# A change to a kernel

A Trainium2 kernel in raw Bass. Each change is traced through the code before it is run; then its result is given, and at the end why.

## The inputs

From the reference program:

~~~python
D_MODEL = 1024
BATCH = 1
SEQ = 256
DEPTH = 2
RET_HEAD_DIM = 128
RET_WIDTH = D_MODEL // 2
RET_HEADS = RET_WIDTH // RET_HEAD_DIM
HGRN_HEAD_DIM = 128
HGRN_WIDTH = D_MODEL - RET_WIDTH
HGRN_HEADS = HGRN_WIDTH // HGRN_HEAD_DIM
MIX_WIDTH = RET_WIDTH + HGRN_WIDTH
IN_WIDTHS = [RET_WIDTH] * 4 + [HGRN_WIDTH] * 5
IN_COLS = sum(IN_WIDTHS)
RET_CHUNK = 128
HGRN_CHUNK = 64
ROPE_BASE = 10000.0
N_EXPERTS = 16
CAPACITY_FACTOR = 2
EXPERT_FF = 1024
NORM_EPS = 1e-6
GRID_W = 64
CTX_LEN = 256
N_MIXERS = 2
N_POOL_GROUPS = 4
POOL_WINDOWS = (2, 4, 8, 16)
POOL_GROUP_DIM = D_MODEL // N_POOL_GROUPS
HEAD_DIM = 128
N_Q_HEADS = D_MODEL // HEAD_DIM
N_KV_HEADS = 2
Q_PER_KV = N_Q_HEADS // N_KV_HEADS
QKV_DIM = (N_Q_HEADS + 2 * N_KV_HEADS) * HEAD_DIM
ROPE_THETA = 10000.0
Q_BLOCK = 128
D_FF = 4 * D_MODEL
N_MOD = 6
EPS = 1e-6
N_POOL_LAYERS = (DEPTH + 1) // 2
N_ATTN_LAYERS = DEPTH // 2
_drawn_inputs = setup_inputs
def setup_inputs(seed=0):
    out = dict(first_inputs(seed))
    for name, value in second_inputs(seed + 1).items():
        if name != "x":
            out[name + "_2"] = value
    return out
def setup_inputs(seed=0):
    import zlib
    import numpy as np
    out = dict(_drawn_inputs(seed))
    spreads = {}
    factors = {'ret_norm_g': 3.622,
     'hgrn_norm_g': 3.33,
     'lower_bounds': 7.72,
     'norm2_g': 2.814,
     'final_norm_g': 2.946,
     'g_mix_pre_2': 3.313,
     'g_mlp_post_2': 2.847,
     'g_q_2': 8.0,
     'g_k_2': 8.0,
     'g_mix_post_2': 5.041,
     'pool_scale_2': 2.768}
    for name, (base, spread) in spreads.items():
        noise = np.random.default_rng([zlib.crc32(name.encode()), seed]).standard_normal(out[name].shape)
        drawn = base * np.exp(spread * noise) if base else spread * noise
        out[name] = __import__('jax').numpy.asarray(drawn.astype(out[name].dtype))
    for name, factor in factors.items():
        out[name] = (out[name] * factor).astype(out[name].dtype)
    return out
~~~

## The kernel

This version passes the check below. Parts that the changes do not touch are left out, as marked.

~~~python
import itertools
from contextlib import ExitStack
import numpy as np
import concourse.bass as bass
from concourse import mybir
ALU = mybir.AluOpType
ACT = mybir.ActivationFunctionType
F32 = mybir.dt.float32
F32R = mybir.dt.float32r
BF16 = mybir.dt.bfloat16
U8 = mybir.dt.uint8
U32 = mybir.dt.uint32
AX = mybir.AxisListType
P = 128
D = 1024
KC = D // P
S = 256
NT = S // P
DEPTH = 2
H4 = 4
W4 = H4 * P
IN_COLS = 9 * W4
NEXP = 16
CAP = 2 * S // NEXP
FF = 1024
DFF = 4096
NMOD = 6
NQ, NKV = 8, 2
# ... lines 29 to 36 left out
RING1 = 7
RING2 = 4
LATE = RING1 + 2
EARLY = RING1 + 3
# ... lines 41 to 43 left out
for _name, _w in (("norm1_g", 16), ("norm2_g", 16), ("ret_g", 8), ("hgrn_g", 8), ("lower", 8),
                  ("b_ada", 96), ("g_mix_pre", 16), ("g_mix_post", 16), ("g_mlp_pre", 16),
                  ("g_mlp_post", 16), ("c", 8), ("c_ctx", 8)):
# ... lines 47 to 66 stand in the diff
ROWS = GROUP * CAP
SPREADS = ((0, 0, GROUP, 6), (0, GROUP, NEXP, 7), (1, 0, NEXP, 6))
# ... lines 69 to 75 left out
def build_program(nc, x, cols, w_in, w_out, w_router, w_gate, w_up, w_down, final_g, ctx_x, w_ada,
# ... lines 77 to 81 left out
    def place(name, shape, dtype=F32, where=None):
        size = int(np.prod(shape[1:])) * (1 if dtype == U8 else 2 if dtype == BF16 else 4)
        offset = at[0] if where is None else here[where]
        here[name] = offset
        if where is None:
            at[0] += (size + 31) // 32 * 32
        return nc.alloc_sbuf_tensor_at(name, list(shape), dtype, offset=offset)
    ring = place("ring", [P, RING1, SLOT])
    ident_all = place("consts_sb", [P, NCONST])
# ... lines 91 to 104 stand in the diff
    first_at = at[0]
    xs = place("xs", [P, NT, D])
# ... lines 107 to 125 left out
    ada_s = place("ada_rows", [P, 512])
# ... lines 127 to 152 left out
    logit = place("logit", [P, NT, NEXP])
# ... lines 154 to 179 left out
    ada_t = place("ada_rows_2", [P, 512], where="ctx_gate_row")
# ... lines 181 to 236 left out
    psum = [es.enter_context(nc.psum_tensor(f"bank{i}", [P, 512], F32)) for i in range(8)]
    sems = {}
    def S_(name):
        if name not in sems:
            sems[name] = es.enter_context(nc.semaphore(name))
        return sems[name]
    landed = [S_(f"landed{i}") for i in range(RING1 + 4)]
    weights_used = S_("weights_used")
    bank_full = [S_(f"bank_full{i}") for i in range(8)]
    bank_free = [S_(f"bank_free{i}") for i in range(8)]
    def C(name, i=None, n=1):
        a, b = COLS[name]
        return col[:, a:b] if i is None else col[:, a + i:a + i + n]
    def K(name):
        a, b = CONSTS[name]
        return ident_all[:, a:b]
    ident = K("ident")
    items, free_at, count = {}, {}, [0, [0] * (RING1 + 4), [0] * (RING1 + 4)]
    def item(name, slot, dmas):
        count[1][slot] += 16 * dmas
        items[name] = (slot, count[0], count[1][slot])
        free_at[name] = count[2][slot]
        count[0] += 1
        count[2][slot] = count[0]
    rounded_free = []
# ... lines 262 to 286 stand in the diff
                    item(("moe", layer, e, n + part), slot, 2 if (e, n) == (0, 0) else 1)
# ... lines 288 to 296 left out
    for layer in range(DEPTH):
# ... lines 298 to 305 left out
    def wait_landed(pe, name):
        slot, _, value = items[name]
        pe.wait_ge(landed[slot], value)
        return slot_of(slot)
    def slot_of(slot):
        if slot in (LATE, EARLY):
# ... lines 312 to 317 left out
    def take(pe, name, bank, readers=1):
        if frees[bank]:
            pe.wait_ge(bank_free[bank], frees[bank])
        frees[bank] += readers
        read_by[name] = (bank_free[bank], frees[bank])
        where_is[name] = (bank, None, None)
        return psum[bank]
    def fill(ins, name):
        bank = where_is[name][0]
        filled[bank] += 1
        where_is[name] = (bank, bank_full[bank], filled[bank])
        ins.then_inc(bank_full[bank], 1)
    def fill_and_release(ins, name, item_name):
        where_is[name] = (where_is[name][0], weights_used, items[item_name][1] + 1)
        ins.then_inc(weights_used, 1)
    def full(eng, name):
        bank, sem, value = where_is[name]
        eng.wait_ge(sem, value)
        return psum[bank]
    def freed(eng, name):
        eng.wait_ge(*read_by[name])
# ... lines 339 to 344 left out
        slot, part = split_item(l, j)[0], slice(half * SLOT // 2, (half + 1) * SLOT // 2)
# ... lines 346 to 358 left out
        def then_inc(self, sem, n, value=None):
            self.ins.then_inc(sem, n)
            self.totals[id(sem)] = self.totals.get(id(sem), 0) + n
            self.mine = (sem, value or self.totals[id(sem)])
# ... lines 363 to 370 left out
    FORWARD, BACKWARD = 1, 0
# ... lines 372 to 385 left out
    def _(pe):
        mm, turn = nc.tensor.matmul, nc.tensor.transpose
        turned = [None]
        def transposes(tag, src, ready, first=4):
            for t in range(NT):
                ready(t)
                for b in range(4):
                    bank = (first + b) % 8
# ... lines 394 to 410 left out
        def product(ps, left, right, first, last):
            (lh, ll), (rh, rl) = left, right
# ... lines 413 to 440 stand in the diff
            transposes(("x1", l), lambda t: xs[:, t, :], xs_ready)
            proj_bank = [0]
            def take_proj(name, readers=1):
                b = proj_bank[0]
                proj_bank[0] = (b + 1) % 4
                return take(pe, name, b, readers)
# ... lines 447 to 491 left out
            def turn_ret(i):
# ... lines 493 to 499 stand in the diff
                            ins = turn(ps[:, at_:at_ + P], rot[:, i, t, head * P:(head + 1) * P],
                                       ident)
                    fill(ins, name)
            def ret_scores():
                for i in range(2):
                    for pair in range(2):
# ... lines 506 to 512 stand in the diff
                    fill(ins, name)
# ... lines 514 to 526 left out
            def hgrn_level(lv):
                pe.wait_ge(S_("level_ready"), len(WIDTHS) * l + lv + 1)
                kd, qd = kdec[:, lv % 2, :, :], (qeven, qodd)[lv % 2]
                for i in range(2):
                    name = ("level", l, lv, i)
                    ps = take(pe, name, 4 + i)
                    for j in range(H4):
                        if WIDTHS[lv] < P:
                            head, key, query = 2 * i + j // 2, j % 2, j % 2
                        else:
                            head, key, query = j, i, 1 - i
# ... lines 538 to 570 left out
            next_level, early_done = [0], [0]
# ... lines 572 to 589 stand in the diff
                    if kind == HFF:
                        turn_ret(0)
                    elif kind == HFB:
                        turn_ret(1)
# ... lines 594 to 599 stand in the diff
                        ret_out()
# ... lines 601 to 608 stand in the diff
                    for b in (2 * half, 2 * half + 1):
                        name = (("mix", l), b)
                        ps = take(pe, name, 4 + b) if t == 0 else psum[4 + b]
                        for c in (2 * b, 2 * b + 1):
                            at_ = (c % 2) * S + t * P
                            ins = turn(ps[:, at_:at_ + P], xs[:, t, c * P:(c + 1) * P], ident)
# ... lines 615 to 621 stand in the diff
                    freed(pe, ("w_out", l, n, t))
# ... lines 623 to 642 left out
            names = [("w_out", l, 0, t) for t in range(NT)]
# ... lines 644 to 657 stand in the diff
                if t == NT - 1:
                    fill_and_release(ins, name, ("w_out", l, 1))
# ... lines 660 to 676 stand in the diff
                what, first, end, bank = SPREADS[part]
                ps = take(pe, name, bank)
# ... lines 679 to 711 left out
            def gate_and_up(e):
# ... lines 713 to 718 left out
                for n in ((0, 1) if e == 0 else ()):
                    w = wait_landed(pe, ("moe", l, e, n)).rearrange(
# ... lines 721 to 965 left out
        def mlp(l):
# ... lines 967 to 979 left out
            with pe.Fori(0, 4) as i:
                for b in range(2):
                    wh, wl = parts(b, KC)
                    for pair in range(2):
# ... lines 984 to 987 left out
                        for c in X_ORDER:
# ... lines 989 to 992 left out
                            for j in (2 * pair, 2 * pair + 1):
# ... lines 994 to 1000 left out
                                elif c == X_ORDER[-1]:
                                    ins.then_inc(weights_used, 1)
                wait_banks(range(2, 6))
                for b in range(2):
# ... lines 1005 to 1007 left out
                    for t in range(tiles):
                        for half in range(2):
                            k = (b * tiles + t) * 2 + half
                            pe.wait_ge(S_("out_added"), i * (4 * tiles) + (base_o + k + 5))
                            for c in range(4):
                                row = slice(t * P, (t + 1) * P)
# ... lines 1014 to 1017 left out
                            if (t, half) == (tiles - 1, 1):
                                ins.then_inc(weights_used, 1)
# ... lines 1020 to 1027 stand in the diff
        for t in range(NT):
            xs2_ready(t)
        for c in range(KC):
            name = ("pool_d", c // 2)
            ps = take(pe, name, 4 + c // 2) if c % 2 == 0 else ps
            some = ps[:, (c % 2) * S:(c % 2 + 1) * S]
# ... lines 1034 to 1081 left out
        def turn_keys():
            pe.wait_ge(S_("k_rot_ready"), NT)
            ps = take(pe, "kT", 0)
            for g in range(NKV):
                for t in range(NT):
# ... lines 1087 to 1093 stand in the diff
        post_rows("rows_mix1", 4)
        for t in range(NT):
# ... lines 1096 to 1113 left out
        for pair in range(2):
            turn_queries(pair, 2 + pair)
        for pair in range(2):
# ... lines 1117 to 1160 left out
        for t in range(NT):
            for n in range(2):
# ... lines 1163 to 1171 left out
                if t == NT - 1:
                    fill_and_release(ins, name, it)
                else:
# ... lines 1175 to 1182 stand in the diff
        mlp(1)
    @block.scalar
    def _(act):
# ... lines 1186 to 1222 left out
        def high_item(l, j, halves=range(2)):
# ... lines 1224 to 1226 left out
            if before:
                act.wait_ge(weights_used, before)
# ... lines 1229 to 1237 left out
        act.wait_ge(S_("ones_ready"), 1)
        root_table()
        act.wait_ge(S_("cols"), 16)
        def exp_and_silu():
# ... lines 1242 to 1250 stand in the diff
            def ready(t):
# ... lines 1252 to 1257 left out
        for l in range(DEPTH):
# ... lines 1259 to 1309 left out
            for t in range(2):
                name = ("same", l, t)
                ps = full(act, name)
                free(f(AD[:, 4 * t:4 * t + 4, :], ps[:, :].rearrange("p (a t) -> p a t", a=4),
# ... lines 1314 to 1320 stand in the diff
                        name = ("proj", l, kind, t)
# ... lines 1322 to 1324 left out
                        if (kind, t) == (HG, NT - 1):
# ... lines 1326 to 1329 left out
                            for i in range(2):
                                name = ("level", l, len(LEVELS), i)
                                ps = full(act, name)
# ... lines 1333 to 1340 stand in the diff
                                ps = full(act, ("ret_o", l, i))
                                f(sq[:, i, :], ps[:, :], ACT.Square).then_inc(
                                    S_("ret_sq_ready"), 1)
                        if t and kind != HG:
                            high_item(l, following[kind])
            def mix_gain(c):
                return C("ret_g", H4 * l + c) if c < H4 else C("hgrn_g", H4 * l + c - H4)
            high_chunks(("mix", l), mix_gain, (0, 1))
            for t in range(NT):
                name = ("hgrn_o", l, t)
                ps = full(act, name)
                step(f(kdec[:, t, 0:2, :].rearrange("p a n -> p (a n)"), ps[:, :],
                       ACT.Square, accum_out=ssq[:, t:t + 1]))
                f(std[:, t:t + 1], ssq[:, t:t + 1], ACT.Sqrt, bias=eps[:, :],
# ... lines 1355 to 1362 stand in the diff
            def odd_rows(t):
# ... lines 1364 to 1371 left out
            for t in range(NT):
                norm_stats(1, lambda _, t=t: out_ready(t), lambda _, t=t: h[:, t, :],
# ... lines 1374 to 1387 stand in the diff
                           accum_out=ssq[:, 2 + t:3 + t]))
                f(std[:, 2:4], ssq[:, 2:4], ACT.Sqrt, bias=eps[:, :],
# ... lines 1390 to 1521 left out
        def mlp_high(l, i, n, quarters, used=None):
            slot, number, value = items[("mlp", l, n % 4)]
            shift = n // 4
            if 0 in quarters:
                act.wait_ge(landed[slot], per_item * (i + shift) + value)
                act.wait_ge(weights_used, used or 4 * (i + shift) + (number - 1))
# ... lines 1528 to 1532 left out
        def mlp(l):
            T, base_h, base_i = S, hid_done[l], mlp_base[l]
            def relus(i, b, units):
                for j in units:
                    if j < 3:
                        act.wait_ge(S_("hidden_full"), 6 * i + (24 * l + 3 * b + j + 1))
                    else:
                        act.wait_ge(weights_used, 4 * i + (base_i + b + 1))
# ... lines 1541 to 1555 left out
        def high_modulated(tag, l, ready=lambda b: None):
            for b in (1, 3):
                ready(b)
                ps = full(act, (tag, b))
                for c in (2 * b, 2 * b + 1):
                    at_ = (c % 2) * S
                    step(f(x_full[:, c, :], ps[:, at_:at_ + S], ACT.Identity,
                           scale=mod_gain[:, l, 1, 0, c:c + 1],
                           bias=mods[:, l, 3 * KC + c, 0:1]))
                part = slice(2 * b, 2 * b + 2)
# ... lines 1566 to 1572 stand in the diff
            mlp_high(0, 0, 0, ((0, 1, 2), (3,))[t], items[("mix2", 0, 0)][1])
# ... lines 1574 to 1578 left out
        mlp(0)
# ... lines 1580 to 1586 stand in the diff
        for t in range(NT):
# ... lines 1588 to 1612 left out
        for pair in range(2):
# ... lines 1614 to 1632 left out
        first_high(1)
# ... lines 1634 to 1644 stand in the diff
            post_norm(t, 1)
    @block.vector
    def _(dve):
# ... lines 1648 to 1650 left out
        tt, ts, stt = turn(v.tensor_tensor), turn(v.tensor_scalar), turn(v.scalar_tensor_tensor)
# ... lines 1652 to 1681 left out
        def split_chunks(tag, gain, after=lambda b: None, banks=range(4)):
# ... lines 1683 to 1694 left out
        def ada_bias(tag, batch):
            ps = full(dve, tag)
            runs = []
            for k, (layer, n) in enumerate(batch):
                if runs and runs[-1][0] == layer and runs[-1][1] + runs[-1][3] == n:
# ... lines 1700 to 1710 stand in the diff
        def gains(layer, which, pre):
# ... lines 1712 to 1738 left out
        for l in range(DEPTH):
# ... lines 1740 to 1796 left out
            def widen(lv):
# ... lines 1798 to 1801 left out
                late, early = (split(hf[:, FORWARD, :, :])[:, :, 1, m - 1:m],
# ... lines 1803 to 1832 left out
            for kind in PROJECTIONS[5:]:
# ... lines 1834 to 1838 left out
                if kind == HG:
                    low_item(OUT_0)
                    for t in range(NT):
                        expect("ret_sq_ready")
                        reduce(rstat[:, 0, t, :], sq[:, t, :].rearrange("p (h d) -> p h d", h=H4),
                               AX.X, ALU.add).then_inc(S_("ret_sum_ready"), 1)
# ... lines 1845 to 1850 left out
                    for t in range(NT):
                        tt(xs[:, t, 0:W4].rearrange("p (h d) -> p h d", h=H4),
# ... lines 1853 to 1859 stand in the diff
            for t in range(NT):
# ... lines 1861 to 1912 left out
            for r in range(CAP // 8):
# ... lines 1914 to 1916 left out
                tick(top8_at(topi[:, part], top[:, part], a))
# ... lines 1918 to 1924 stand in the diff
                tt(spread[:, what, first:end, :],
                   src[:, :].unsqueeze(1).broadcast_to([NEXP, end - first, CAP]),
                   delta[:, first:end, :], ALU.mult).then_inc(S_("spread_ready"), 1)
# ... lines 1928 to 1964 left out
            def add_sums(g, t):
                for half in range(2):
                    name = ("sum", l, g, t, half)
# ... lines 1968 to 1975 stand in the diff
                normalise(NT, lambda t: cx[:, t, :], lambda t: cxn[:, t, :], "ctx_rows_ready",
# ... lines 1977 to 1981 left out
            def ctx_add(i):
# ... lines 1983 to 1986 left out
                for t in range(NT):
                    tick(stt(cy[:, t, :], cy[:, t, :], rinv[:, 2 + t:3 + t], crow[:, :],
                             ALU.mult, ALU.mult))
                    tt(cx[:, t, :], cx[:, t, :], cy[:, t, :],
                       ALU.add).then_inc(S_("ctx_x_ready"), 1)
            def ctx_step(e):
# ... lines 1993 to 2001 left out
                elif (l, e) == (1, 14):
                    for t in range(NT):
                        freed(dve, ("ckv", t))
                    reduce(ckst[:, 0, :], cksq[:, :, :].rearrange("p t (h d) -> p (t h) d", h=NKV),
                           AX.X, ALU.add).then_inc(S_("ctx_k_sum_ready"), 1)
# ... lines 2007 to 2009 left out
                    for t in range(NT):
                        rows_ = ckk[:, t, :].rearrange("p (h d) -> p h d", h=NKV)
# ... lines 2012 to 2074 left out
        for half in range(2):
# ... lines 2076 to 2279 left out
        ps = full(dve, "kT")
# ... lines 2281 to 2318 left out
        for half in range(2):
            part = slice(half * 512, (half + 1) * 512)
            stt(x4[:, 1, part], gated_sum[:, part], rinv[:, 1:2], x4[:, 1, part], ALU.mult,
                ALU.add).then_inc(S_(("last_half_ready", "x4_ready")[half]), 1)
    @block.gpsimd
    def _(pool):
        g = nc.gpsimd
# ... lines 2326 to 2338 stand in the diff
            turn.tick()
            turn(g.tensor_tensor)(cdg[:, :, :], ident.unsqueeze(1).broadcast_to([P, KC, P]),
                                  cgate[:, :].unsqueeze(2).broadcast_to([P, KC, P]),
                                  ALU.mult).then_inc(S_("ctx_diag_ready"), 1)
        tt = turn(g.tensor_tensor)
# ... lines 2344 to 2366 left out
        for half in range(2):
            freed(pool, ("pool_scale", half))
        slot, _, value = items[("mix2", 0, 0)]
# ... lines 2370 to 2373 left out
        for half in range(2):
            some = w[:, 2 * half:2 * half + 2, :, :]
            tt(some, some, scale[:, 2 * half:2 * half + 2, :].unsqueeze(2)
               .broadcast_to([P, 2, 2, 256]), ALU.mult).then_inc(S_("pool_w_ready"), 1)
# ... lines 2378 to 2384 stand in the diff
        diagonal(1, 1, 0, "g_mlp_post")
# ... lines 2386 to 2388 left out
    def _(sp):
        for t in range(NT):
            sp.dma_start(h[:, t, :], x[t * P:(t + 1) * P, :]).then_inc(
                S_(("x_landed", "x_landed_1")[t]), 16)
        def load(name, sources, view):
            slot = items[name][0]
            if free_at[name]:
                sp.wait_ge(weights_used, free_at[name])
            for out_, src in zip(view(slot_of(slot)), sources):
                sp.dma_start(out_, src).then_inc(landed[slot], 16)
# ... lines 2399 to 2404 left out
        for l in range(DEPTH):
            def early(name):
                what, owner, n = name
                if what == "mix":
                    kind = PROJECTIONS[n]
                    src = w_in[l, :, kind * 512:(kind + 1) * 512]
                else:
                    src = (w_ada if what == "ada" else w_out)[owner, :, n * 512:(n + 1) * 512]
                if name == ("mix", l, 0):
                    halves = src.rearrange("(a c p) n -> a p c n", a=2, p=P)
                    if free_at[name]:
                        sp.wait_ge(weights_used, free_at[name])
                    whole = eight(slot_of(items[name][0]))[0]
                    sp.dma_start(whole[:, 0:4, :], halves[0]).then_inc(S_("first_landed"), 16)
                    sp.dma_start(whole[:, 4:8, :], halves[1]).then_inc(landed[items[name][0]], 16)
                else:
                    load(name, chunked(src), eight)
                if name == ("mix", 0, 0):
                    sp.dma_start(ident_all[:, P:], consts[:, P:]).then_inc(S_("tables"), 16)
                    sp.dma_start(AD[:, :, :].rearrange("p a b -> p (a b)")[:, 0:len(LEVELS) * P],
                                 masks).then_inc(S_("masks"), 16)
# ... lines 2426 to 2430 left out
            def load_expert(e, n):
                if e == 0 and n < 2:
                    load(("moe", l, e, n), [w[l, 0, :, :].rearrange(
                        "(p a k) f -> a p (k f)", p=P, a=4)[n] for w in (w_gate, w_up)],
                         lambda s_: [s_[:, 0:SLOT // 2], s_[:, SLOT // 2:]])
                else:
                    load(("moe", l, e, n), [expert_source(e, n)], lambda s_: [s_])
# ... lines 2438 to 2453 stand in the diff
                    for part, what in enumerate((cx, cy)):
                        sp.dma_start(saved[part].rearrange("(t p) d -> p t d", p=P),
                                     what[:, :, :]).then_inc(S_("ctx_saved"), 16)
            def load_ctx(what):
# ... lines 2458 to 2463 left out
                    at_ = what // 2 * 512
                    load(("ctx", what), chunked(w_mlp_in[0, :, at_:at_ + 512]), eight)
# ... lines 2466 to 2473 stand in the diff
                    sp.dma_start(cx[:, :, :], ctx_x.rearrange("(t p) d -> p t d", p=P)).then_inc(
                        S_("ctx_landed"), 16)
                    sp.dma_start(cband[:, :, :, :].rearrange("p a b c -> p (a b c)"),
                                 bands).then_inc(S_("ctx_band_landed"), 16)
                    sp.dma_start(cy[0:1, 0, :], pool_scale.partition_broadcast(1)).then_inc(
                        S_("ctx_scale_landed"), 16)
                else:
                    sp.wait_ge(S_("ctx_saved"), 32)
                    for what, signal, part in ((cx, "ctx_landed", 0), (cy, "ctx_y_landed", 1)):
# ... lines 2483 to 2505 stand in the diff
            def block2_load(name):
# ... lines 2507 to 2517 left out
            if l == 0:
                sp.wait_ge(S_("ctx_x_ready"), 2 * NT)
# ... lines 2520 to 2532 left out
            for n in range(4):
                sp.wait_ge(weights_used, free_at[("mlp", l, n)])
# ... lines 2535 to 2539 left out
            with sp.Fori(0, 3) as i:
                for n in range(4):
                    number = items[("mlp", l, n)][1]
                    sp.wait_ge(weights_used, 4 * i + (number + 1))
                    at_ = bass.ds(i * 1024 + (1024 + n % 2 * 512), 512)
                    mlp_load(n, w_mlp_in[l, :, at_], w_mlp_out[l, at_, :])
        sp.wait_ge(S_("x4_ready"), X4_TOTAL - 1)
        sp.dma_start(out[0:P, :], x4[:, 0, :]).then_inc(S_("stored"), 16)
        sp.wait_ge(S_("last_half_ready"), 1)
        sp.dma_start(out[P:2 * P, 0:512], x4[:, 1, 0:512]).then_inc(S_("stored"), 16)
        sp.wait_ge(S_("x4_ready"), X4_TOTAL)
        sp.dma_start(out[P:2 * P, 512:1024], x4[:, 1, 512:1024]).then_inc(S_("stored"), 16)
        sp.wait_ge(S_("stored"), 16 * 3)
# ... lines 2553 to 2555 left out
def shape_constants():
    f = np.float32
    tok = np.arange(S)
    half = P // 2
# ... lines 2560 to 2564 left out
        return a.reshape(NT, P, -1).transpose(1, 0, 2).reshape(P, -1)
# ... lines 2566 to 2580 stand in the diff
                     1).astype(f)
# ... lines 2582 to 2598 left out
def kernel(**inputs):
# ... lines 2600 to 2623 left out
    args = {k[3:]: nc.dram_tensor(k, v.shape, mybir.dt.from_np(v.dtype),
                                  kind="ExternalInput").ap() for k, v in arrays.items()}
# ... lines 2626 to 2630 left out
~~~

## The check

Each version is built for the chip and then run in the instruction-level simulator with its race detector on. The run must end, and the outputs must be finite and agree with the reference within bounds. A version can fail by a data race, a semaphore race, a deadlock, NaN or inf, wrong values, a read of memory that it has not written, or a refusal by the build. The simulator fills memory that was never written with NaN and refuses most reads of bytes that still belong to an earlier tile.

## Change 1, to the kernel above

~~~diff
--- before.py
+++ after.py
@@ -47,20 +47,21 @@
     COLS[_name] = (_n, _n + _w)
     _n += _w
 NCOLS = _n
+BATCH = 10
 CONSTS = {}
 _n = 0
 for _name, _w in (("ident", P), ("cos", NT * P), ("sin", NT * P), ("decay", H4 * 3 * P),
-                  ("sel", 2), ("token", NT), ("delta", NEXP)):
+                  ("sel", 2 * BATCH), ("token", NT)):
     CONSTS[_name] = (_n, _n + _w)
     _n += _w
 NCONST = _n
 RQ, RK, RV, RG, HQ, HFF, HFB, HI, HG = range(9)
 PROJECTIONS = (RQ, RK, HFF, HFB, HQ, RV, HI, RG, HG)
-EARLY_AFTER = ((RV, 0), (RV, 1), (HI, 1), (RG, 0), (HG, 0), (HG, 1))
+ADA_AFTER = {(RK, 1): "d", (HFF, 1): "own", (HFB, 1): "d", (HQ, 1): "own", (RV, 0): "d",
+             (RV, 1): "own", (HI, 0): "d", (HI, 1): "own", (RG, 0): "d", (HG, 0): "d"}
 def pieces(layer, first, end):
     return [(layer, n) for n in range(first, end)]
-ADA_EARLY = (pieces(0, 0, 6), pieces(0, 10, 12) + pieces(1, 0, 4))
-ADA_REST = (pieces(0, 6, 10), pieces(1, 4, 6) + pieces(1, 10, 12))
+ADA_MIX = (pieces(0, 0, 10), pieces(0, 10, 12) + pieces(1, 0, 6) + pieces(1, 10, 12))
 ADA_LAST = pieces(1, 8, 10) + pieces(1, 6, 8)
 GROUP = 4
 NGROUP = NEXP // GROUP
@@ -91,14 +92,13 @@
     col = place("cols_sb", [P, NCOLS])
     mods = place("mods", [P, DEPTH, NMOD * KC, 2])
     mod_gain = place("mod_gain", [P, DEPTH, 2, 2, KC])
-    cT = place("silu_c", [P, KC, 32])
+    cT = place("silu_c", [P, KC * 32 + 2 * (BATCH - 1)])
+    c_at = cT[:, 2 * (BATCH - 1):].rearrange("p (c n) -> p c n", n=32)
     ones = place("ones", [P, P])
     lb = place("lower_bound", [P, 3, DEPTH, H4])
-    eps = place("eps", [P, 1])
-    spare = place("spare", [P, 1])
-    ssq = place("ssq", [P, 4])
-    std = place("std", [P, 4])
-    rinv = place("rinv", [P, 4])
+    small = place("small", [P, 14])
+    ssq, std, rinv = (small[:, 4 * n:4 * n + 4] for n in range(3))
+    eps, spare = small[:, 12:13], small[:, 13:14]
     mask = place("mask_sb", [P, len(LEVELS), P], U8)
     h = place("h", [P, NT, D])
     h_at = here["h"]
@@ -262,25 +262,21 @@
     for layer in range(DEPTH):
         rounded_free.append(count[2][4:6])
         a, b, c, d = sorted(range(4), key=lambda slot: count[2][slot])
-        early = iter(ADA_EARLY[layer])
+        own = RING1 - 1
+        early = iter(ADA_MIX[layer])
         for n, kind in enumerate(PROJECTIONS):
-            if (kind, 0) in EARLY_AFTER:
-                item(("ada", *next(early)), d, 1)
-            item(("mix", layer, n), (a, b, c, d, a, b, c, a, b)[n], 1)
-            if (kind, 1) in EARLY_AFTER:
-                item(("ada", *next(early)), d, 1)
-        for piece, slot in zip(ADA_REST[layer], (b, d)):
-            item(("ada", *piece), slot, 1)
+            for half in range(2):
+                if half:
+                    item(("mix", layer, n), (a, b, c)[n % 3], 1)
+                if (kind, half) in ADA_AFTER:
+                    item(("ada", *next(early)), {"d": d, "own": own}[ADA_AFTER[kind, half]], 1)
         rounded = [4 + (SPLITS * layer + j) % 2 for j in (OUT_0, OUT_1)]
-        own = RING1 - 1
         for n in range(2):
-            item(("w_out", layer, n), (c, a)[n], 1)
+            item(("w_out", layer, n), (a, b)[n], 1)
             count[2][rounded[n]] = count[0]
-        for piece, slot in zip(ADA_REST[layer][2:], (b, d)):
-            item(("ada", *piece), slot, 1)
-        slots = itertools.chain((rounded[0], c, RING1, RING1 + 1, own, EARLY, a, b, d, rounded[1],
+        slots = itertools.chain((c, d, RING1, RING1 + 1, own, EARLY, a, rounded[0], b, rounded[1],
                                  LATE),
-                                itertools.cycle((c, rounded[0], own, a, b, d, rounded[1])))
+                                itertools.cycle((c, d, own, a, rounded[0], b, rounded[1])))
         for e in range(NEXP):
             for n in (0, 2):
                 for part, slot in enumerate(sorted(itertools.islice(slots, 2))):
@@ -413,28 +409,29 @@
             mm(ps, lh, rh, start=first, stop=False, skip_group_check=True)
             mm(ps, lh, rl, start=False, stop=False, skip_group_check=True)
             return mm(ps, ll, rh, start=False, stop=last, skip_group_check=True)
-        def ada_item(piece, bank):
-            tag = ("ada", *piece)
-            w = wait_landed(pe, tag).rearrange("p (c n) -> p c n", c=KC)
-            if piece == (0, 0):
+        def ada_item(tag, batch, n, bank):
+            name, piece = ("row", *tag), ("ada", *batch[n])
+            w = wait_landed(pe, piece).rearrange("p (c n) -> p c n", c=KC)
+            if batch[n] == (0, 0):
                 pe.wait_ge(S_("silu_c_ready"), 2)
-            ps = take(pe, ("row", *piece), bank)
+            ps = take(pe, name, bank) if n == 0 else psum[bank]
             for k in range(2):
                 for g in range(4):
-                    ins = mm(ps[32 * g:32 * g + 32, :], cT[:, 2 * g + k, :], w[:, 2 * g + k, :],
-                             start=k == 0, stop=k == 1)
-            fill_and_release(ins, ("row", *piece), tag)
-        columns_bank = {}
-        def ada_columns(tag, batch, k, bank, rows_=ada_s):
-            freed(pe, ("row", *batch[k]))
-            if k == 0:
-                columns_bank[tag] = take(pe, tag, bank)
+                    at_ = 32 * (2 * g + k) + 2 * (BATCH - 1 - n)
+                    ins = mm(ps[32 * g:32 * g + 32, :], cT[:, at_:at_ + 32], w[:, 2 * g + k, :],
+                             start=(n, k) == (0, 0), stop=(n, k) == (len(batch) - 1, 1),
+                             skip_group_check=True)
+            if n == len(batch) - 1:
+                fill_and_release(ins, name, piece)
+            else:
+                ins.then_inc(weights_used, 1)
+        def ada_columns(tag, batch, bank, rows_=ada_s):
+            freed(pe, ("row", *tag))
+            ps, some = take(pe, tag, bank), 2 * len(batch)
             for j in range(4):
-                at_ = 8 * k + 2 * j
-                ins = mm(columns_bank[tag][:, at_:at_ + 2], rows_[:, j * P:(j + 1) * P], K("sel"),
-                         start=True, stop=True)
-            if k == len(batch) - 1:
-                fill(ins, tag)
+                ins = mm(ps[:, j * some:(j + 1) * some], rows_[:, j * P:(j + 1) * P],
+                         K("sel")[:, 0:some], start=True, stop=True)
+            fill(ins, tag)
         pe.wait_ge(S_("consts"), 16)
         pe.wait_ge(S_("ones_ready"), 1)
         for l in range(DEPTH):
@@ -493,7 +490,7 @@
                 pe.wait_ge(S_("rot_ready"), (2 * l + i) * NT + NT)
                 for pair in range(2):
                     name = ("retT", l, i, pair)
-                    ps = take(pe, name, 4 + 2 * i + pair)
+                    ps = take_proj(name) if (i, pair) == (1, 1) else take(pe, name, 4 + 2 * i + pair)
                     for head in (2 * pair, 2 * pair + 1):
                         for t in range(NT):
                             at_ = (head % 2) * S + t * P
@@ -506,7 +503,7 @@
                         freed(pe, ("retT", l, i, pair))
                 for head in range(H4):
                     name = ("ret_s", l, head)
-                    ps = take(pe, name, 4 + head)
+                    ps = take(pe, name, 4 + head) if head < H4 - 1 else take_proj(name)
                     for t in range(NT):
                         ins = mm(ps[:, t * S:(t + 1) * S], retT[:, 1, head, t * P:(t + 1) * P],
                                  retT[:, 0, head, :], start=True, stop=True)
@@ -572,18 +569,10 @@
             def one_level():
                 hgrn_level(next_level[0])
                 next_level[0] += 1
-            def early_columns(k):
-                ada_columns(("early", l), ADA_EARLY[l], k, 7)
-            def early_ada():
-                k = early_done[0]
-                if k:
-                    early_columns(k - 1)
-                ada_item(ADA_EARLY[l][k], 6)
-                early_done[0] += 1
-            def rest_ada(k):
-                ada_item(ADA_REST[l][k], 2)
-            def rest_columns(k):
-                ada_columns(("rest", l), ADA_REST[l], k, 3)
+            def ada_after(kind, half):
+                if (kind, half) in ADA_AFTER:
+                    ada_item(("mods", l), ADA_MIX[l], early_done[0], 7)
+                    early_done[0] += 1
             for n, kind in enumerate(PROJECTIONS):
                 if kind in (HQ, HFF, HFB):
                     project_features(n, kind)
@@ -594,6 +583,7 @@
                     else:
                         ret_scores()
                         hgrn_same()
+                    ada_after(kind, 1)
                     continue
                 for t in range(NT):
                     if (kind, t) == (HG, 1):
@@ -601,8 +591,7 @@
                     project_rows(n, kind, t)
                     if kind not in (RQ, RK):
                         one_level()
-                    if (kind, t) in EARLY_AFTER:
-                        early_ada()
+                    ada_after(kind, t)
             def turn_mixed(half, ready):
                 for t in range(NT):
                     ready(t)
@@ -615,7 +604,6 @@
                         if t == NT - 1:
                             fill(ins, name)
             turn_mixed(0, lambda t: pe.wait_ge(S_("ret_rows_ready"), NT * l + t + 1))
-            early_columns(len(ADA_EARLY[l]) - 1)
             hgrn_out()
             def turn_rows(t):
                 for n in range(2):
@@ -644,14 +632,10 @@
             out_0 = len(PROJECTIONS)
             rows_times(take(pe, names[0], 0), 0, out_0, 1, chunks=first)
             turn_mixed(1, lambda t: freed(pe, ("hgrn_o", l, t)))
-            rest_ada(0)
             rows_times(take(pe, names[1], 1), 1, out_0, None, chunks=first)
             fill(rows_times(psum[0], 0, out_0, 1, chunks=second), names[0])
-            rest_columns(0)
-            rest_ada(1)
             fill_and_release(rows_times(psum[1], 1, out_0, None, chunks=second), names[1],
                              ("w_out", l, 0))
-            rest_columns(1)
             for t in range(NT):
                 name = ("w_out", l, 1, t)
                 ins = rows_times(take(pe, name, t), t, out_0 + 1, None, amid if t else {})
@@ -660,17 +644,14 @@
                 else:
                     fill(ins, name)
             turn_rows(1)
-            rest_ada(2)
             logits(1)
-            rest_columns(2)
+            ada_columns(("mods", l), ADA_MIX[l], 3)
             pe.wait_ge(S_("affinity_ready"), NT * (l + 1))
             name = ("affT", l)
             ps = take(pe, name, 5)
             for t in range(NT):
                 ins = turn(ps[0:NEXP, t * P:(t + 1) * P], aff[:, t, :], ident)
             fill(ins, name)
-            rest_ada(3)
-            rest_columns(3)
             def spread_out(part):
                 pe.wait_ge(S_("spread_ready"), 3 * l + part + 1)
                 name = ("spread", l, part)
@@ -1020,8 +1001,10 @@
                             else:
                                 ins.then_inc(S_("out_full"), 1)
         def last_columns(k, bank, rows_=ada_s):
-            ada_columns(("last", k), ADA_LAST[k:k + 1], 0, bank, rows_)
-        ada_item(ADA_LAST[0], 2)
+            ada_columns(("last", k), ADA_LAST[k:k + 1], bank, rows_)
+        def last_item(k, bank):
+            ada_item(("last", k), ADA_LAST[k:k + 1], 0, bank)
+        last_item(0, 2)
         pe.wait_ge(S_("mix0_diag_ready"), 1)
         rows_of(cdg, "rows_mix0", 0)
         pe.wait_ge(S_("bands_landed"), 16)
@@ -1087,7 +1070,7 @@
                     at_ = g * S + t * P
                     ins = turn(ps[:, at_:at_ + P], kv[:, t, 0, g * P:(g + 1) * P], ident)
             fill(ins, "kT")
-        ada_item(ADA_LAST[1], 1)
+        last_item(1, 1)
         turn_tile(0)
         last_columns(1, 1)
         pe.wait_ge(S_("out_added"), out_done[1] + 8)
@@ -1175,8 +1158,8 @@
                     fill(ins, name)
             if t == 0:
                 post_rows("rows_mlp1", 2)
-        ada_item(ADA_LAST[2], 0)
-        ada_item(ADA_LAST[3], 1)
+        last_item(2, 0)
+        last_item(3, 1)
         last_columns(2, 2)
         transposes("xm1", lambda t: xs2[:, t, :], xs2_ready, first=4)
         last_columns(3, 3, ada_t)
@@ -1242,9 +1225,9 @@
             expect("lower_shifted")
             f(lb[:, 2, :, :], lb[:, 2, :, :], ACT.Exp).then_inc(S_("lower_exp"), 1)
             for i, name in enumerate(("c", "c_ctx")):
-                f(cT[:, :, i], C(name), ACT.Silu).then_inc(S_("silu_c_ready"), 1)
-        def ada_row(piece, rows_=ada_s):
-            name = ("row", *piece)
+                f(c_at[:, :, i], C(name), ACT.Silu).then_inc(S_("silu_c_ready"), 1)
+        def ada_row(tag, rows_=ada_s):
+            name = ("row", *tag)
             ps = full(act, name)
             free(f(rows_[:, :], ps[:, :], ACT.Copy), name)
         def x_tile_ready(l):
@@ -1314,7 +1297,6 @@
                        ACT.Copy), name)
             where = {RV: ret_v, HI: hg_v, RG: ret_gate, HG: hg_gate}
             following = {RV: RG_ROWS, HI: HG_ROWS, RG: OUT_0, HG: OUT_1}
-            early = iter(ADA_EARLY[l])
             for kind in PROJECTIONS:
                 if kind in where:
                     for t in range(NT):
@@ -1333,8 +1315,6 @@
                                 free(f(AO[:, i, :, :],
                                        ps[:, :].rearrange("p (a t) -> p a t", a=H4),
                                        ACT.Copy), name)
-                        if (kind, t) in EARLY_AFTER:
-                            ada_row(next(early))
                         if (kind, t) == (HG, 0):
                             full(act, ("ret_o", l, NT - 1))
                             for i in range(NT):
@@ -1355,8 +1335,7 @@
                   scale=1.0 / W4).then_inc(S_("std_ready"), 1)
             high_item(l, OUT_1)
             high_chunks(("mix", l), mix_gain, (2, 3))
-            for k in range(2):
-                ada_row(ADA_REST[l][k])
+            ada_row(("mods", l))
             def out_ready(t):
                 for n in range(2):
                     freed(act, ("w_out", l, n, t))
@@ -1374,14 +1353,12 @@
                            lambda _, t=t: xs[:, t, :], first=t)
                 odd_rows(t)
             step(f(spare[:, :], eps[:, :], ACT.Exp))
-            ada_row(ADA_REST[l][2])
             for t in range(NT):
                 expect("router_max_ready")
                 name = ("logit", l, t)
                 ps = full(act, name)
                 free(f(logit[:, t, :], ps[:, 0:NEXP], ACT.Exp, scale=rinv[:, t:t + 1],
                        bias=rstats[:, t, 1:2], accum_out=rstats[:, t, 2:3]), name)
-            ada_row(ADA_REST[l][3])
             def ctx_stats(src):
                 for t in range(NT):
                     step(f(cxn[:, t, :], src[:, t, :], ACT.Square,
@@ -1566,7 +1543,7 @@
                 free(f(x_high[:, part, :], x_full[:, part, :], ACT.Copy), (tag, b))
         for t in range(NT):
             pre_norm(t, 1)
-        ada_row(ADA_LAST[0])
+        ada_row(("last", 0))
         row_of("rows_mix0", 0, 0)
         odd_chunks("pool_d", lambda c: diffT[:, c, :], lambda c: mod_gain[:, 0, 0, 0, c:c + 1])
         for t in range(NT):
@@ -1580,7 +1557,7 @@
         post_norm(0, 1)
         pre_norm(0, 1)
         post_norm(1, 1)
-        ada_row(ADA_LAST[1])
+        ada_row(("last", 1))
         odd_modulated(0)
         pre_norm(1, 1)
         row_of("rows_mix1", 0, 0)
@@ -1634,11 +1611,11 @@
         for t in range(NT):
             bank_stats(t, [("wo", n, t) for n in range(2)])
             if t:
-                ada_row(ADA_LAST[2])
+                ada_row(("last", 2))
             pre_norm(t, 1)
             if t == 0:
                 row_of("rows_mlp1", 0, 1)
-        ada_row(ADA_LAST[3], ada_t)
+        ada_row(("last", 3), ada_t)
         high_modulated("xm1", 1, lambda b: freed(act, ("last", 2 + b // 2)))
         mlp(1)
         for t in range(NT):
@@ -1700,11 +1677,14 @@
                     runs[-1][3] += 1
                 else:
                     runs.append([layer, n, k, 1])
+            turned = ps[:, 0:8 * len(batch)].rearrange("p (j k b) -> p k j b", j=4, b=2)
             for layer, n, k, some in runs:
-                ins = tt(mods[:, layer, 4 * n:4 * (n + some), :],
-                         ps[:, 8 * k:8 * (k + some)].rearrange("p (a b) -> p a b", b=2),
-                         C("b_ada", NMOD * KC * layer + 4 * n, 4 * some).unsqueeze(2)
-                         .broadcast_to([P, 4 * some, 2]), ALU.add)
+                ins = tt(mods[:, layer, 4 * n:4 * (n + some), :].rearrange(
+                             "p (k j) b -> p k j b", j=4),
+                         turned[:, k:k + some, :, :],
+                         C("b_ada", NMOD * KC * layer + 4 * n, 4 * some).rearrange(
+                             "p (k j) -> p k j", j=4).unsqueeze(3)
+                         .broadcast_to([P, some, 4, 2]), ALU.add)
                 if k + some < len(batch):
                     tick(ins)
             free(ins, tag)
@@ -1853,7 +1833,6 @@
                            ret_rows[:, t, :].rearrange("p (h d) -> p h d", h=H4),
                            rstat[:, 2, t, :].unsqueeze(2).broadcast_to([P, H4, P]),
                            ALU.mult).then_inc(S_("ret_rows_ready"), 1)
-                    ada_bias(("early", l), ADA_EARLY[l])
             def mix_gain(c):
                 return C("ret_g", H4 * l + c) if c < H4 else C("hgrn_g", H4 * l + c - H4)
             split_chunks(("mix", l), mix_gain, banks=(0, 1))
@@ -1918,7 +1897,7 @@
                 if r < CAP // 8 - 1:
                     tick(replace(b, top[:, part], a, -1.0))
             step(copy(topf[:, :], topi[:, :]))
-            delta = K("delta")[0:NEXP, :].unsqueeze(2).broadcast_to([NEXP, NEXP, CAP])
+            delta = ident[0:NEXP, 0:NEXP].unsqueeze(2).broadcast_to([NEXP, NEXP, CAP])
             def spread_rows(part):
                 what, first, end, _ = SPREADS[part]
                 src = (topf, top)[what]
@@ -1968,8 +1947,8 @@
                     ps = full(dve, name)
                     part = slice(half * 512, (half + 1) * 512)
                     free(tt(h[:, t, part], h[:, t, part], ps[:, :], ALU.add), name)
+            ada_bias(("mods", l), ADA_MIX[l])
             gains(l, 0, "g_mix_pre")
-            ada_bias(("rest", l), ADA_REST[l])
             if l == 0:
                 gains(0, 1, "g_mlp_pre")
             def ctx_normalise():
@@ -2326,13 +2305,13 @@
         turn = InTurn(pool, "pool_step")
         g.memset(ones[:, :], 1.0)
         g.memset(eps[:, :], EPS)
-        g.memset(cT[:, :, :], 0.0).then_inc(S_("ones_ready"), 1)
+        g.memset(cT[:, :], 0.0).then_inc(S_("ones_ready"), 1)
         for l in range(DEPTH):
             if l == 0:
                 full(pool, ("cpool_d", 3))
             else:
                 pool.wait_ge(S_("ctx_landed"), 32)
-            freed(pool, ("early", l))
+            freed(pool, ("mods", l))
             at_ = (3 * l + 2) * KC
             turn(g.tensor_tensor)(cgate[:, :], mods[:, 0, at_:at_ + KC, 1],
                                   C(("g_mix_post", "g_mlp_post")[l], 0, KC), ALU.mult)
@@ -2378,7 +2357,7 @@
         diagonal(0, 1, 0, "g_mlp_post")
         split_odd_banks("xm0")
         clear_sums(NT, X4_BEFORE["mlp0"])
-        freed(pool, ("rest", 1))
+        freed(pool, ("mods", 1))
         full(pool, ("rows_mlp0", 0, 1))
         diagonal(1, 0, 0, "g_mix_post")
         full(pool, ("rows_mix1", 0, 1))
@@ -2438,16 +2417,18 @@
             FIRST_OWN = next(n for n in range(6) if items[("moe", l, 0, n)][0] == RING1 - 1)
             names = ([("mix", l, n) for n in range(len(PROJECTIONS))] + [("moe", l, FIRST_OWN)]
                      + [("w_out", l, n) for n in range(2)]
-                     + [("ada", *piece) for piece in ADA_EARLY[l] + ADA_REST[l][0:2]])
+                     + [("ada", *piece) for piece in ADA_MIX[l]])
             def turn_of(name):
                 name = ("moe", l, 0, name[2]) if name[0] == "moe" else name
+                if name == ("ada", *ADA_MIX[l][1]):
+                    return free_at[("mix", l, 3)], items[("mix", l, 3)][1] + 0.5
                 return free_at[name], items[name][1]
             for name in sorted(names, key=turn_of):
                 if name[0] == "moe":
                     load_expert(0, name[2])
                 else:
                     early(name)
-                if (l, name[0]) == (1, "moe"):
+                if name == ("mix", 1, 2):
                     for t in range(NT):
                         for half in range(2):
                             freed(sp, ("cout", 7, t, half))
@@ -2466,8 +2447,6 @@
                 else:
                     at_ = what // 2 * 512
                     load(("ctx", what), chunked(w_mlp_out[0, at_:at_ + 512, :]), four)
-            full(sp, ("hgrn_o", l, NT - 1))
-            sp.wait_ge(S_("ret_sum_ready"), NT * (l + 1))
             def ctx_rows_and_bands():
                 sp.wait_ge(weights_used, items[("moe", l, 0, 3)][1] + 1)
                 if l == 0:
@@ -2483,23 +2462,20 @@
                         sp.dma_start(what[:, :, :], saved[part].rearrange("(t p) d -> p t d", p=P)
                                      ).then_inc(S_(signal), 16)
             for e in range(NEXP):
-                for n in (2, 3, 0, 1, 4, 5) if e == 0 else range(6):
-                    if (e, n) == (1, 2):
-                        full(sp, ("logit", l, NT - 1))
-                        load_expert(1, 4)
-                    if (e, n) == (2, 1):
-                        ctx_rows_and_bands()
-                    if (e, n) not in ((0, FIRST_OWN), (0, 5), (1, 3), (1, 4)):
-                        load_expert(e, n)
-                    if (e, n) == (0, 3):
+                first_two = sorted(range(2), key=lambda n: free_at[("moe", l, 0, n)])
+                for n in (*first_two, 2, 3, 5) if e == 0 else range(6):
+                    if (e, n) == (0, 2):
+                        full(sp, ("hgrn_o", l, NT - 1))
+                        sp.wait_ge(S_("ret_sum_ready"), NT * (l + 1))
+                    if (e, n) == (0, 5):
                         freed(sp, ("hgrn_o", l, NT - 1))
                         sp.dma_start(wr[:, :, :], w_router[l].rearrange("(p c) e -> p c e", c=KC)
                                      ).then_inc(S_("router_landed"), 16)
-                        load_expert(0, 5)
-                        for piece in ADA_REST[l][2:]:
-                            early(("ada", *piece))
-                    if (e, n) == (0, 1):
-                        load_expert(1, 3)
+                    if (e, n) == (1, 4):
+                        full(sp, ("logit", l, NT - 1))
+                    if (e, n) == (2, 1):
+                        ctx_rows_and_bands()
+                    load_expert(e, n)
                 if e in CTX_MID[l]:
                     load_ctx(CTX_MID[l][e])
         for l in range(DEPTH):
@@ -2566,15 +2542,13 @@
     gamma = np.log1p(-(2.0 ** (-5.0 - np.arange(H4, dtype=f)))).astype(f)
     dist = np.abs(np.arange(3 * P)[None, :] - P - np.arange(P)[:, None]).astype(f)
     decay = np.exp(gamma[None, :, None] * dist[:, None, :]) * HEAD_SCALE
-    sel = np.zeros((P, 2), f)
+    sel = np.zeros((P, 2 * BATCH), f)
     for g in range(4):
-        for j in range(2):
+        for j in range(2 * BATCH):
             sel[32 * g + j, j] = 1
     token = np.stack([np.arange(P) + P * t for t in range(NT)], 1)
-    delta = np.zeros((P, NEXP), f)
-    delta[:NEXP] = np.eye(NEXP)
     consts = np.concatenate([np.eye(P), by_tile(cos), by_tile(sin), decay.reshape(P, -1), sel,
-                             token, delta], 1).astype(f)
+                             token], 1).astype(f)
     s = np.arange(P)[:, None]
     u = np.arange(P)[None, :]
     masks = np.stack([(s // (2 * m) == u // (2 * m)) & (s // m != u // m) for m in LEVELS],
~~~

### Trace

1. Hunks in order.
   - Constants: `BATCH = 10`, `sel` widened to 20 columns, `delta` dropped, `ADA_AFTER` and `ADA_MIX` replace the early/rest lists.
   - Placement: `cT` becomes [P, 274] with view `c_at`; `eps`, `spare`, `ssq`, `std`, `rinv` become slices of `small`.
   - Items: the ring slots of the ada, mix, w_out and moe items are reordered.
   - PE: `ada_item` accumulates a whole batch in one bank; `ada_columns` runs once per batch; `retT` (1,1) and `ret_s` head 3 leave bank 7 for `take_proj`; the mix batch goes to bank 7 through `ada_after`; the rest calls go; the columns move to bank 3 after `logits(1)`.
   - Scalar: the four per-piece `ada_row` calls become one `ada_row(("mods", l))` after `high_chunks(("mix", l), mix_gain, (2, 3))`.
   - Vector: `ada_bias` uses a (k j) layout and one call; `delta` comes from `ident`.
   - Pool: `memset` of the 2-D `cT`; `freed` on `("mods", ...)`.
   - SP: load order and waits. Constants: `sel` filled for 20 columns.

2. Does the shifted window put each piece on its own rows? The window is `cT[:, at_:at_ + 32]`, with `at_ = 32 * (2 * g + k) + 2 * (BATCH - 1 - n)`. The values lie at column 18 + 32c + i.
   - n = 0, c = 0: start 18, values at local columns 0 and 1.
   - n = 5, c = 3: start 96 + 8 = 104, value at 114, local 10 and 11.
   - n = 9, c = 7: start 224, value at 242, local 18 and 19; the end is 256, within 274.
   - For n = 0, c = 7 the end is 242 + 32 = 274, exact. The neighbouring chunk's value lies 32 columns away, always outside. Rows of other pieces receive zeros, supplied by `g.memset(cT[:, :], 0.0)` before `ones_ready`.

3. Do the accumulation flags work? `start=(n, k) == (0, 0)` is given once for each g, on a separate 32-partition quadrant. The Trainium skill's PSUM page has a first matmul clear the bank for only the quadrants written, so the four groups stay independent. Later pieces add on set bits. This closes provided nobody else writes bank 7 with a start between piece 0 and piece 9.

4. Do `sel` and `ada_bias` agree? `sel[32 * g + j, j] = 1` for j up to 19 sums the four quadrants. Output column block j has `some` = 20 columns, ordered (k, b). `turned` is "p (j k b) -> p k j b" over 8·10 = 80 columns. Mods index 4n + j matches "(k j)". For a one-piece batch, `some` = 2 gives 8 columns. The `delta` replacement by `ident[0:NEXP, 0:NEXP]` has the same values. These close.

5. How long is bank 7 held? `ps = take(pe, name, bank) if n == 0 else psum[bank]` takes it at the first `ADA_AFTER` entry, (RK, 1). There are ten entries and ten pieces for each layer; the last is (HG, 0), when n = 9 and `fill_and_release` marks the row full. `take` does `frees[bank] += readers`, so bank 7 owes one `bank_free[7]` increment for `("row", "mods", l)`. The printed uses that would fall inside, `retT` (1,1) and `ret_s` head 3, were moved. `hgrn_level` uses `4 + i`, banks 4 and 5. `turn_mixed(0, ...)` uses 4 + b for b = 0, 1, also banks 4 and 5. The banks of the left-out `ret_out` and `hgrn_out` are not shown.

6. Who takes bank 7 next on PE? `turn_mixed(1, ...)` has b in (2, 3), and `ps = take(pe, name, 4 + b) if t == 0`: banks 6 and 7. For b = 3 at t = 0, `pe.wait_ge(bank_free[7], frees[7])` is emitted, with the row's release included in the count. Which instruction gives that release? The only one is `free(f(rows_[:, :], ps[:, :], ACT.Copy), name)` inside `ada_row`, on Scalar.

7. Where is it in Scalar's order? The lines read `high_item(l, OUT_1)`, `high_chunks(("mix", l), mix_gain, (2, 3))`, `ada_row(("mods", l))`. The removed loop called `ada_row(next(early))` right after each projection; those calls are gone, so no earlier release exists. `high_chunks` on banks (2, 3) reads the tiles `(("mix", l), 2)` and `(("mix", l), 3)`; its body is left out, but the data it is named for comes from the transposes of `turn_mixed(1, ...)` alone.

8. When are those tiles full? In `turn_mixed`, `if t == NT - 1: fill(ins, name)`. PE order for half 1 is: t = 0, b = 2 (take bank 6, two transposes); t = 0, b = 3 (take bank 7, wait); then t = 1, b = 2 with its `fill`; then t = 1, b = 3 with its `fill`. Even tile 2 is filled only after the bank 7 wait. In layer 0 Scalar therefore stops in `high_chunks` for `bank_full[6]`, while PE stops for `bank_free[7]`.

9. Could another path break the circle? The row is full early, since the last piece is issued at (HG, 0), but fullness is not release. Vector and Pool have no `free` on `("row", "mods", l)`; `ada_columns` only waits, by `freed(pe, ("row", *tag))`, and comes later still, after `logits(1)`. The old bank 7 user, the early columns, was released by Vector's `ada_bias` before `split_chunks(..., banks=(0, 1))`, so the same take had no dependence on Scalar's later code. If the unseen `hgrn_out` also took bank 7, its wait would come even earlier and Scalar needs `("hgrn_o", l, t)` before `ada_row` as well. Scalar executes its queue in order, so `ada_row` cannot overtake.

10. Remaining places, briefly. `small` holds 14 columns: 0 to 11 for the statistics, 12 and 13 for `eps` and `spare`, no overlap. `c_at[:, :, i]` writes inside the memset area, after the same Pool memset as before. In the SP order, `turn_of` puts the second piece after the fourth mix item; the first-use order of `own` depends on left-out lines. The operands are ordinary fp32 views and their engines do not change.

11. The firm finding is the circle of steps 6 to 8: PE holds the second half of the mixed transposes until Scalar copies the mods row from bank 7, and Scalar reaches that copy only after consuming those transposes. It depends on program order alone, is met in layer 0 on every schedule, and comes before any output. The expected outcome is a stop with waits unmet.

Verdict before the run: it deadlocks (chance of passing: 4 in 100).

### Result

The version deadlocked.

~~~text
DeadlockException: Deadlock detected!
simulate(): machine quiescent with 17 timeline(s) still parked — deadlock:
  Core 0: PE waits for ACT, ACT waits for PE.
  The program has branches, so an instruction said to be still to come may never run.
  Core 0: PE is stuck at I-1132 (Matmult, kernel.py:603): bank_free7 (Sem127) is 1 and must be >= 2. ACT I-7472 (Activation, kernel.py:352) would add 1, but comes 7 instructions after I-7461, where ACT is stuck; 59 more instructions would add to it.
  Core 0: ACT is stuck at I-7461 (EventSemaphore, just before kernel.py:352): bank_full6 (Sem118) is 3 and must be >= 4. PE I-1136 (Matmult, kernel.py:603) would add 1, but comes 3 instructions after I-1132, where PE is stuck; 61 more instructions would add to it.
  Core 0: PL is stuck at I-11666 (EventSemaphore, just before kernel.py:352): bank_full7 (Sem119) is 1 and must be >= 6. PE I-1138 
~~~

## Trying a fix

Steps 6 to 8 found it: PE at I-1132 needs `bank_free7` at 2, held at 1 until ACT's I-7472, while ACT at I-7461 needs `bank_full6` at 4 from I-1136. PL's cut-off line looks like a consequence. The row's copy must precede `high_chunks` of banks (2, 3).

~~~diff
--- before.py
+++ after.py
@@ -1335,6 +1335,6 @@
                   scale=1.0 / W4).then_inc(S_("std_ready"), 1)
             high_item(l, OUT_1)
+            ada_row(("mods", l))
             high_chunks(("mix", l), mix_gain, (2, 3))
-            ada_row(("mods", l))
             def out_ready(t):
                 for n in range(2):
~~~

The row is complete at (HG, 0), before `turn_mixed(1, ...)`, so Scalar can copy it without waiting for those transposes, and the release count stays the same. The copy must survive in `ada_s` until `ada_columns`; a left-out tile sharing those bytes would break this. The stop also hid everything later: bank 3, the rest of the new load order and the vector layout. These leave a moderate risk, though the printed counts agree. Chance of passing: 73 in 100.

The patched version passed the check.

The run confirms that the moved copy ends the stall and that nothing hidden behind it fails the check; it says nothing of margins, and the patched version was not run on a chip. The patch cures the fault: it swaps two calls in ScalarE's queue and adds no wait. The batch stays whole. What it gives up is that `high_chunks` for (2, 3) now stands behind the row's copy. The forecast's fear for `ada_s` did not come true.

## Why change 1 failed

The deciding rule comes from the code: each take waits for the previous owner's release, so that release must not stand, in its engine's queue, behind output which PE produces only after the take. Before the change bank 7 held the early columns there, and Vector's `ada_bias` released them before it touched the mixed tiles. A chip would hang too: the Trainium skill's PSUM page calls the ScalarE queue strict FIFO, and PE's matmuls start in program order.

The trace in hindsight. The trace's verdict was right, and steps 6 to 8, which decide it, hold. Step 8 relied on the left-out body of `high_chunks`; the stall on bank 6's fill confirms it. Step 5 left the banks of `hgrn_out` open: the message puts PE in `turn_mixed`, which follows it, so PE was not stopped there.

Step 2 says of the neighbouring chunk's value "always outside" without showing it for each n. Recounted, the window ends at 32c + 2(9 − n) + 31, at most 32c + 49, and the next chunk's first value is at 32c + 50, so the conclusion stands.

Step 7 is loose in one phrase: the old code called `ada_row(next(early))` only for the six pairs in `EARLY_AFTER`, not after each projection. Those calls are gone all the same.

Step 10 left the load order on the `own` slot open, because it depends on left-out lines. The patched version passed with that order unchanged.

To carry over. When a change alters which instruction releases a PSUM bank, or when it does so, as batching several results into one bank does, check that the engine giving the release does not first wait, directly or through another engine, for output that PE produces only after taking that bank again.
